# Starting the first two output-projection tiles inside the last head of the GLA and GDN mixers, with the last GDN gate tiles moved earlier

A Trainium2 kernel in raw Bass, reviewed for correctness before it was run.

## The reference

~~~python
import math
import jax, jax.numpy as jnp
from jax import lax
import numpy as np
D_MODEL = 1024
BATCH = 1
SEQ = 512
DEPTH = 2
DEC_BATCH = 8
DEC_SEQ = 16
PAST_LEN = 1024
CHUNK = 64
N_MIXERS = 2
N_GLA_LAYERS = (DEPTH + 1) // 2
N_GDN_LAYERS = DEPTH // 2
DEEPNORM_ALPHA = (2.0 * DEPTH) ** 0.25
DEEPNORM_BETA = (8.0 * DEPTH) ** -0.25
LN_EPS = 1e-5
RMS_EPS = 1e-6
L2_EPS = 1e-6
FFN_RES = 0.5
GLA_HEADS = 4
GLA_DK = D_MODEL // 2 // GLA_HEADS
GLA_DV = D_MODEL // GLA_HEADS
GLA_GATE_RANK = 16
GLA_GATE_TAU = 16.0
GLA_QK_W = GLA_HEADS * GLA_DK
GLA_V_W = GLA_HEADS * GLA_DV
GLA_IN = 2 * GLA_QK_W + 2 * GLA_V_W
GDN_HEAD_DIM = 128
GDN_QK_HEADS = D_MODEL // GDN_HEAD_DIM
GDN_V_HEADS = 2 * GDN_QK_HEADS
GDN_KEY_W = GDN_QK_HEADS * GDN_HEAD_DIM
GDN_VAL_W = GDN_V_HEADS * GDN_HEAD_DIM
GDN_CONV = 4
GDN_CONV_DIM = 2 * GDN_KEY_W + GDN_VAL_W
GDN_IN = GDN_CONV_DIM + GDN_VAL_W + 2 * GDN_V_HEADS
D_FF = ((8 * D_MODEL // 3 + 127) // 128) * 128
kernel_name = 'hybrid_gla_gdn_macaron_stream_step'
def layer_norm(x, g, b):
    xf = x.astype(jnp.float32)
    mu = jnp.mean(xf, -1, keepdims=True)
    var = jnp.mean(jnp.square(xf - mu), -1, keepdims=True)
    return ((xf - mu) * lax.rsqrt(var + LN_EPS) * g + b).astype(x.dtype)
def rms_norm(x, g):
    xf = x.astype(jnp.float32)
    return xf * lax.rsqrt(jnp.mean(xf * xf, -1, keepdims=True) + RMS_EPS) * g
def l2_norm(x):
    xf = x.astype(jnp.float32)
    return xf * lax.rsqrt(jnp.sum(xf * xf, -1, keepdims=True) + L2_EPS)
def swiglu_ffn(x, w_gu, w_d):
    gate, up = jnp.split(x @ w_gu, 2, axis=-1)
    return (jax.nn.silu(gate) * up) @ w_d
def to_chunks(a, chunk):
    b, t = a.shape[:2]
    a = a.reshape((b, t // chunk, chunk) + a.shape[2:])
    return jnp.moveaxis(a, (1, 3), (0, 2))
def from_chunks(a):
    a = jnp.moveaxis(a, (0, 2), (1, 3))
    b, n, c, h, d = a.shape
    return a.reshape(b, n * c, h, d)
def gla_recurrence(q, k, v, log_a, s0, chunk):
    mask = jnp.tril(jnp.ones((chunk, chunk), bool))
    def step(s, inp):
        qc, kc, vc, gc = inp
        bcum = jnp.cumsum(gc, axis=2)
        b_last = bcum[:, :, -1:, :]
        q_dec = qc * jnp.exp(bcum)
        k_inv = kc * jnp.exp(-bcum)
        att = jnp.where(mask, jnp.einsum('bhid,bhjd->bhij', q_dec, k_inv), 0.0)
        o = jnp.einsum('bhij,bhjv->bhiv', att, vc) + jnp.einsum('bhid,bhdv->bhiv', q_dec, s)
        k_end = kc * jnp.exp(b_last - bcum)
        s = jnp.exp(b_last[:, :, 0, :])[..., None] * s + jnp.einsum('bhjd,bhjv->bhdv', k_end, vc)
        return s, o
    f32 = jnp.float32
    xs = (to_chunks(q.astype(f32), chunk), to_chunks(k.astype(f32), chunk),
          to_chunks(v.astype(f32), chunk), to_chunks(log_a.astype(f32), chunk))
    s, o = lax.scan(step, s0.astype(f32), xs)
    return from_chunks(o), s
def gated_delta_recurrence(q, k, v, g, beta, s0, chunk):
    dk = q.shape[-1]
    tril_incl = jnp.tril(jnp.ones((chunk, chunk), bool))
    strict = jnp.tril(jnp.ones((chunk, chunk), bool), -1)
    eye = jnp.eye(chunk, dtype=jnp.float32)
    def step(s, inp):
        qc, kc, vc, gc, bc = inp
        gcum = jnp.cumsum(gc, axis=-1)
        diff = gcum[..., :, None] - gcum[..., None, :]
        decay = jnp.where(tril_incl, jnp.exp(jnp.where(tril_incl, diff, 0.0)), 0.0)
        kb = kc * bc[..., None]
        m = jnp.where(strict, jnp.einsum('bhid,bhjd->bhij', kb, kc) * decay, 0.0)
        rhs = jnp.concatenate([kb * jnp.exp(gcum)[..., None], vc * bc[..., None]], axis=-1)
        sol = lax.linalg.triangular_solve(eye + m, rhs, left_side=True, lower=True, unit_diagonal=True)
        w, u = sol[..., :dk], sol[..., dk:]
        v_new = u - jnp.einsum('bhid,bhdv->bhiv', w, s)
        att = jnp.einsum('bhid,bhjd->bhij', qc, kc) * decay
        o = (jnp.einsum('bhid,bhdv->bhiv', qc * jnp.exp(gcum)[..., None], s)
             + jnp.einsum('bhij,bhjv->bhiv', att, v_new))
        g_last = gcum[..., -1]
        k_end = kc * jnp.exp(g_last[..., None] - gcum)[..., None]
        s = jnp.exp(g_last)[..., None, None] * s + jnp.einsum('bhjd,bhjv->bhdv', k_end, v_new)
        return s, o
    f32 = jnp.float32
    xs = (to_chunks(q.astype(f32), chunk), to_chunks(k.astype(f32), chunk), to_chunks(v.astype(f32), chunk),
          to_chunks(g.astype(f32), chunk), to_chunks(beta.astype(f32), chunk))
    s, o = lax.scan(step, s0.astype(f32), xs)
    return from_chunks(o), s
def gla_mixer(x, s0, w_in, w_a1, w_a2, b_a, norm_g, w_o, chunk):
    b, t, _ = x.shape
    q, k, v, r = jnp.split(x @ w_in, [GLA_QK_W, 2 * GLA_QK_W, 2 * GLA_QK_W + GLA_V_W], axis=-1)
    q = q.reshape(b, t, GLA_HEADS, GLA_DK) * (GLA_DK ** -0.5)
    k = k.reshape(b, t, GLA_HEADS, GLA_DK)
    v = v.reshape(b, t, GLA_HEADS, GLA_DV)
    gate_logits = ((x @ w_a1) @ w_a2 + b_a).astype(jnp.float32)
    log_a = (jax.nn.log_sigmoid(gate_logits) / GLA_GATE_TAU).reshape(b, t, GLA_HEADS, GLA_DK)
    o, s = gla_recurrence(q, k, v, log_a, s0, chunk)
    o = rms_norm(o, norm_g).reshape(b, t, GLA_V_W) * jax.nn.silu(r.astype(jnp.float32))
    return o.astype(x.dtype) @ w_o, s
def gdn_mixer(x, s0, conv_hist, w_in, conv_w, a_log, dt_bias, norm_g, w_o, chunk):
    b, t, _ = x.shape
    qkv, z, a, bt = jnp.split(x @ w_in, [GDN_CONV_DIM, GDN_CONV_DIM + GDN_VAL_W,
                                         GDN_CONV_DIM + GDN_VAL_W + GDN_V_HEADS], axis=-1)
    xp = jnp.concatenate([conv_hist.astype(qkv.dtype), qkv], axis=1)
    conv = xp[:, 0:t] * conv_w[0]
    for j in range(1, GDN_CONV):
        conv = conv + xp[:, j:j + t] * conv_w[j]
    new_hist = xp[:, t:]
    qkv = jax.nn.silu(conv)
    q, k, v = jnp.split(qkv, [GDN_KEY_W, 2 * GDN_KEY_W], axis=-1)
    rep = GDN_V_HEADS // GDN_QK_HEADS
    q = jnp.repeat(l2_norm(q.reshape(b, t, GDN_QK_HEADS, GDN_HEAD_DIM)) * (GDN_HEAD_DIM ** -0.5), rep, axis=2)
    k = jnp.repeat(l2_norm(k.reshape(b, t, GDN_QK_HEADS, GDN_HEAD_DIM)), rep, axis=2)
    v = v.reshape(b, t, GDN_V_HEADS, GDN_HEAD_DIM)
    beta = jax.nn.sigmoid(bt.astype(jnp.float32))
    g = -jnp.exp(a_log) * jax.nn.softplus(a.astype(jnp.float32) + dt_bias)
    o, s = gated_delta_recurrence(q, k, v, g, beta, s0, chunk)
    zg = jax.nn.silu(z.astype(jnp.float32)).reshape(b, t, GDN_V_HEADS, GDN_HEAD_DIM)
    o = (rms_norm(o, norm_g) * zg).reshape(b, t, GDN_VAL_W)
    return o.astype(x.dtype) @ w_o, s, new_hist
def trunk(x, s_gla, s_gdn, conv_hist, ln_g, ln_b, ffn1_w_gu, ffn1_w_d, ffn2_w_gu, ffn2_w_d,
          gla_w_in, gla_w_a1, gla_w_a2, gla_b_a, gla_norm_g, gla_w_o,
          gdn_w_in, gdn_conv_w, gdn_a_log, gdn_dt_bias, gdn_norm_g, gdn_w_o):
    chunk = min(CHUNK, x.shape[1])
    new_gla, new_gdn, new_conv = [], [], []
    for i in range(DEPTH):
        x = layer_norm(DEEPNORM_ALPHA * x + FFN_RES * swiglu_ffn(x, ffn1_w_gu[i], ffn1_w_d[i]), ln_g[i, 0], ln_b[i, 0])
        j = i // N_MIXERS
        if i % N_MIXERS == 0:
            y, s = gla_mixer(x, s_gla[:, j], gla_w_in[j], gla_w_a1[j], gla_w_a2[j], gla_b_a[j],
                             gla_norm_g[j], gla_w_o[j], chunk)
            new_gla.append(s)
        else:
            y, s, c = gdn_mixer(x, s_gdn[:, j], conv_hist[:, j], gdn_w_in[j], gdn_conv_w[j], gdn_a_log[j],
                                gdn_dt_bias[j], gdn_norm_g[j], gdn_w_o[j], chunk)
            new_gdn.append(s)
            new_conv.append(c)
        x = layer_norm(DEEPNORM_ALPHA * x + y, ln_g[i, 1], ln_b[i, 1])
        x = layer_norm(DEEPNORM_ALPHA * x + FFN_RES * swiglu_ffn(x, ffn2_w_gu[i], ffn2_w_d[i]), ln_g[i, 2], ln_b[i, 2])
    return x, jnp.stack(new_gla, 1), jnp.stack(new_gdn, 1), jnp.stack(new_conv, 1)
def setup_inputs(seed: int = 0) -> dict:
    key = jax.random.key(seed)
    ks = jax.random.split(key, 24)
    f32 = jnp.float32
    def nrm(k, shape, scale):
        return jax.random.normal(k, shape, f32) * scale
    dt = jnp.exp(jax.random.uniform(ks[22], (N_GDN_LAYERS, GDN_V_HEADS), f32, math.log(1e-3), math.log(1e-1)))
    return {
        'x_prompt': nrm(ks[0], (BATCH, SEQ, D_MODEL), 1.0),
        'x_sample': nrm(ks[1], (DEC_BATCH, DEC_SEQ, D_MODEL), 1.0),
        'state_gla': nrm(ks[2], (DEC_BATCH, N_GLA_LAYERS, GLA_HEADS, GLA_DK, GLA_DV), 0.5),
        'state_gdn': nrm(ks[3], (DEC_BATCH, N_GDN_LAYERS, GDN_V_HEADS, GDN_HEAD_DIM, GDN_HEAD_DIM), 0.5),
        'state_gdn_conv': nrm(ks[4], (DEC_BATCH, N_GDN_LAYERS, GDN_CONV - 1, GDN_CONV_DIM), 1.0),
        'ln_g': 1.0 + nrm(ks[5], (DEPTH, 3, D_MODEL), 0.02),
        'ln_b': nrm(ks[6], (DEPTH, 3, D_MODEL), 0.02),
        'ffn1_w_gu': nrm(ks[7], (DEPTH, D_MODEL, 2 * D_FF), D_MODEL ** -0.5),
        'ffn1_w_d': nrm(ks[8], (DEPTH, D_FF, D_MODEL), D_FF ** -0.5 * DEEPNORM_BETA),
        'ffn2_w_gu': nrm(ks[9], (DEPTH, D_MODEL, 2 * D_FF), D_MODEL ** -0.5),
        'ffn2_w_d': nrm(ks[10], (DEPTH, D_FF, D_MODEL), D_FF ** -0.5 * DEEPNORM_BETA),
        'gla_w_in': nrm(ks[11], (N_GLA_LAYERS, D_MODEL, GLA_IN), D_MODEL ** -0.5),
        'gla_w_a1': nrm(ks[12], (N_GLA_LAYERS, D_MODEL, GLA_GATE_RANK), D_MODEL ** -0.5),
        'gla_w_a2': nrm(ks[13], (N_GLA_LAYERS, GLA_GATE_RANK, GLA_QK_W), GLA_GATE_RANK ** -0.5),
        'gla_b_a': nrm(ks[14], (N_GLA_LAYERS, GLA_QK_W), 0.1),
        'gla_norm_g': 1.0 + nrm(ks[15], (N_GLA_LAYERS, GLA_DV), 0.02),
        'gla_w_o': nrm(ks[16], (N_GLA_LAYERS, GLA_V_W, D_MODEL), GLA_V_W ** -0.5 * DEEPNORM_BETA),
        'gdn_w_in': nrm(ks[17], (N_GDN_LAYERS, D_MODEL, GDN_IN), D_MODEL ** -0.5),
        'gdn_conv_w': nrm(ks[18], (N_GDN_LAYERS, GDN_CONV, GDN_CONV_DIM), GDN_CONV ** -0.5),
        'gdn_a_log': jnp.log(jax.random.uniform(ks[19], (N_GDN_LAYERS, GDN_V_HEADS), f32, 1.0, 16.0)),
        'gdn_dt_bias': dt + jnp.log(-jnp.expm1(-dt)),
        'gdn_norm_g': 1.0 + nrm(ks[20], (N_GDN_LAYERS, GDN_HEAD_DIM), 0.02),
        'gdn_w_o': nrm(ks[21], (N_GDN_LAYERS, GDN_VAL_W, D_MODEL), GDN_VAL_W ** -0.5 * DEEPNORM_BETA),
    }
def reference(x_prompt, x_sample, state_gla, state_gdn, state_gdn_conv, ln_g, ln_b,
              ffn1_w_gu, ffn1_w_d, ffn2_w_gu, ffn2_w_d,
              gla_w_in, gla_w_a1, gla_w_a2, gla_b_a, gla_norm_g, gla_w_o,
              gdn_w_in, gdn_conv_w, gdn_a_log, gdn_dt_bias, gdn_norm_g, gdn_w_o):
    f32 = jnp.float32
    nb = x_prompt.shape[0]
    zero_gla = jnp.zeros((nb, N_GLA_LAYERS, GLA_HEADS, GLA_DK, GLA_DV), f32)
    zero_gdn = jnp.zeros((nb, N_GDN_LAYERS, GDN_V_HEADS, GDN_HEAD_DIM, GDN_HEAD_DIM), f32)
    zero_conv = jnp.zeros((nb, N_GDN_LAYERS, GDN_CONV - 1, GDN_CONV_DIM), x_prompt.dtype)
    y_prompt, gla_p, gdn_p, conv_p = trunk(
        x_prompt, zero_gla, zero_gdn, zero_conv, ln_g, ln_b, ffn1_w_gu, ffn1_w_d, ffn2_w_gu, ffn2_w_d,
        gla_w_in, gla_w_a1, gla_w_a2, gla_b_a, gla_norm_g, gla_w_o,
        gdn_w_in, gdn_conv_w, gdn_a_log, gdn_dt_bias, gdn_norm_g, gdn_w_o)
    y_sample, gla_s, gdn_s, conv_s = trunk(
        x_sample, state_gla, state_gdn, state_gdn_conv, ln_g, ln_b, ffn1_w_gu, ffn1_w_d, ffn2_w_gu, ffn2_w_d,
        gla_w_in, gla_w_a1, gla_w_a2, gla_b_a, gla_norm_g, gla_w_o,
        gdn_w_in, gdn_conv_w, gdn_a_log, gdn_dt_bias, gdn_norm_g, gdn_w_o)
    return (y_prompt, y_sample, gla_p, gdn_p, conv_p, gla_s, gdn_s, conv_s)
_drawn_inputs = setup_inputs
def setup_inputs(seed=0):
    import zlib
    import numpy as np
    out = dict(_drawn_inputs(seed))
    spreads = {}
    factors = {'gla_norm_g': 8.0, 'gdn_norm_g': 8.0}
    for name, (base, spread) in spreads.items():
        noise = np.random.default_rng([zlib.crc32(name.encode()), seed]).standard_normal(out[name].shape)
        drawn = base * np.exp(spread * noise) if base else spread * noise
        out[name] = __import__('jax').numpy.asarray(drawn.astype(out[name].dtype))
    for name, factor in factors.items():
        out[name] = (out[name] * factor).astype(out[name].dtype)
    return out
~~~

## The kernel before

This version passed the check below.

Parts that the change does not touch are left out, as marked.

~~~python
from contextlib import ExitStack
import numpy as np
import concourse.bass as bass
from concourse import mybir
F32 = mybir.dt.float32
F32R = mybir.dt.float32r
U32 = mybir.dt.uint32
ALU = mybir.AluOpType
ACT = mybir.ActivationFunctionType
P = 128
D = 1024
KT = D // P
SEQ = 512
STREAMS, SLEN = 8, 16
TOK = SEQ + STREAMS * SLEN
TT = TOK // P
HALF = TOK // 2
PT = SEQ // P
DEPTH = 2
D_FF = 2816
FT = D_FF // P
GROUPS = (8, 7, 7)
N_FFN = 2 * DEPTH
GLA_HEADS = 4
GLA_CHUNK = 64
NCK = SEQ // GLA_CHUNK
GATE_TAU = 16.0
RANK = 16
GDN_KH = 8
GDN_VH = 16
CONV = 4
HIST = CONV - 1
XPW = HIST + SEQ + STREAMS * (HIST + SLEN)
XS0 = HIST + SEQ
LEVELS = 7
SMALL = 5
LN_EPS, RMS_EPS, L2_EPS = 1e-5, 1e-6, 1e-6
ALPHA = (2.0 * DEPTH) ** 0.25
NEG = -1.0e30
PLAN = [("ffn", 0), ("gla", 0), ("ffn", 1), ("ffn", 2), ("gdn", 0), ("ffn", 3)]
CH_FFN = 2 * FT + len(GROUPS) * KT
CH_GLA = GLA_HEADS * 6 + KT
CH_GDN = 2 * (GDN_KH // 2 * 6 + KT)
N_CHUNKS = sum({"ffn": CH_FFN, "gla": CH_GLA, "gdn": CH_GDN}[kind] for kind, _ in PLAN)
C_ID, C_ONES, C_L128, C_L64, C_L16, C_BO16 = (P * i for i in range(6))
C_MASK = 6 * P
C_EYE = C_MASK + SMALL * 32
C_M8 = C_EYE + 32
C_MEAN = C_M8 + STREAMS
C_PAR = C_MEAN + 2
C_PCOL = C_MEAN + 8
ROWS = 32
NROW = P // ROWS
N_CONST = C_PCOL + 2 * P
C_NEG128, C_NEG16 = N_CONST, N_CONST + P
N_LOADED = N_CONST + 2 * P
# ... lines 57 to 80 left out
def build(nc, wstream, x_in, consts, ln_cols, w_a1, w_a2, b_a, norm_cols, w_ab, a_dt, conv_w, hist_in,
          gla_s, gdn_s, y_out, gla_p_out, gdn_p_out, hist_out, gla_s_out, gdn_s_out):
    with ExitStack() as ctx:
        def sb(name, shape, dt=F32):
            return ctx.enter_context(nc.sbuf_tensor(name, shape, dt))
# ... lines 86 to 104 left out
        gem = ctx.enter_context(nc.psum_tensor("gem", [P, 2, 2, 512], F32))
        msc = ctx.enter_context(nc.psum_tensor("msc", [P, 4, 512], F32))
# ... lines 107 to 121 left out
        class Signal:
            def __init__(self, name, per=1, by=1, before=0):
                self.sem = ctx.enter_context(nc.semaphore(name))
# ... lines 125 to 134 left out
        def number(T):
            return T.n if isinstance(T, Tile) else T
        def half(T):
            return T // 2 if isinstance(T, int) else T.half
        loaded = [Signal("chunk_loaded_even", by=16), Signal("chunk_loaded_odd", by=16)]
# ... lines 140 to 150 left out
        LN_OF = {("ffn", 0): 0, ("gla", 0): 1, ("ffn", 1): 2, ("ffn", 2): 3, ("gdn", 0): 4, ("ffn", 3): 5}
# ... lines 152 to 160 left out
        N_IN = 4
        def pe_tile(pe, T, par, kts, rh, rl, before=None):
            if not (isinstance(T, int) and T < 2):
                pe.wait_ge(evacuated[par].sem, evacuated[par].at(half(T) - 1))
            pe.wait_ge(lo_ready.sem, lo_ready.at(T))
            for k in range(kts):
                if before:
                    before(k)
                w_hi, w_lo = wh[:, par, k * P:(k + 1) * P], wl[:, par, k * P:(k + 1) * P]
                for n, (w, r) in enumerate(((w_hi, rh), (w_hi, rl), (w_lo, rh))):
                    for s in range(2):
                        mm = pe.matmul(gem[:, par, s, 0:HALF], w, r[:, k, s * HALF:(s + 1) * HALF],
                                       start=(k == 0 and n == 0), stop=(k == kts - 1 and n == 2))
            mm.then_inc(tile_done.sem, tile_done.by)
        def slot(par):
            return gem[:, par, :, 0:HALF]
        def halves(ap):
            return ap.rearrange("p (s n) -> p s n", s=2)
        def act_split(act, T, par):
# ... lines 180 to 183 left out
            if not (isinstance(T, int) and T < 0):
                act.wait_ge(tile_done.sem, tile_done.at(T))
            act.copy(wh[:, par, :], raw[:, par, :]).then_inc(hi_ready.sem, hi_ready.by)
        def loop(eng, n, body, peel_first=False, peel_last=False):
            lo, hi = 0, n
# ... lines 189 to 198 left out
            if peel_last:
                body(n - 1)
        def in_line(n, body):
            for i in range(n):
                body(i)
        def sp_supply(sp):
            with sp.Fori(1, N_CHUNKS // 2) as i:
                for par in range(2):
                    T = tile(0, 2, i, par)
                    sp.wait_ge(lo_ready.sem, lo_ready.at(T) - 2)
                    sp.dma_start(raw[:, par, :], wstream[number(T)]).then_inc(loaded[par].sem, loaded[par].by)
        def pool_supply(pool, first, end):
            def body(i):
                for par in range(2):
                    T = tile(first, 2, i, par)
                    pool.wait_ge(hi_ready.sem, hi_ready.at(T))
                    pool.tensor_tensor(wl[:, par, :], raw[:, par, :], wh[:, par, :].bitcast(F32),
                                              ALU.subtract)\
                       .then_inc(lo_ready.sem, lo_ready.by)
            loop(pool, (end - first) // 2, body)
        gate = view(0, TOK)
# ... lines 220 to 229 left out
        def pe_ffn(pe, occ):
            for g, n, f0, b_up, b_down in ffn_parts(occ):
# ... lines 232 to 236 left out
                in_line(n, up)
                def down(i):
                    for par in range(2):
                        def need(k):
                            if k == 0:
                                pe.wait_ge(hid_lo.sem, hid_lo.at(f0 + n - 2))
# ... lines 243 to 246 left out
        def act_ffn(act, occ):
            for g, n, f0, b_up, b_down in ffn_parts(occ):
                def up(i):
                    T = tile(b_up, 2, i, 0)
                    act.wait_ge(tile_done.sem, tile_done.at(T))
                    act_split(act, T, 0)
                    if not (isinstance(T, int) and T < 2):
                        act.wait_ge(evacuated[1].sem, evacuated[1].at(half(T) - 1))
                    act.activation(halves(gate), slot(0), ACT.Silu).then_inc(evacuated[0].sem, evacuated[0].by)
                    act_split(act, tile(b_up, 2, i, 1), 1)
                loop(act, n, up, peel_first=(occ == 0 and g == 0))
                last = g == len(GROUPS) - 1
                def down(i):
                    for par in range(2):
                        T = tile(b_down, 2, i, par)
# ... lines 262 to 265 left out
        def dve_ffn(dve, occ):
            for g, n, f0, b_up, b_down in ffn_parts(occ):
                def up(i):
                    T = tile(b_up, 2, i, 1)
                    dve.wait_ge(evacuated[0].sem, evacuated[0].at(half(T)))
                    dve.wait_ge(tile_done.sem, tile_done.at(T))
                    if not (isinstance(i, int) and f0 + i < 1):
                        dve.wait_ge(hid_lo.sem, hid_lo.at(f0 + i - 1))
                    dve.tensor_tensor(halves(hid), halves(gate), slot(1), ALU.mult)\
                       .then_inc(evacuated[1].sem, 1)
                    dve.wait_ge(evacuated[1].sem, evacuated[1].at(half(T)))
                    dve.tensor_copy(hh[:, i, :], hid).then_inc(hid_hi.sem, 1)
                    dve.wait_ge(hid_hi.sem, hid_hi.at(f0 + i))
                    dve.tensor_tensor(hl[:, i, :], hid, hh[:, i, :].bitcast(F32), ALU.subtract)\
# ... lines 280 to 285 left out
        def act_square(act, ph, T, par, i):
            k = i * 2 + (KT * LN_OF[ph] + par)
            act.wait_ge(evacuated[par].sem, evacuated[par].at(half(T)))
            if not (isinstance(k, int) and k < 1):
                act.wait_ge(sum_ready.sem, sum_ready.at(k - 1, 1))
            act.activation(zsq, x[:, i * 2 + par, :], ACT.Square).then_inc(sq_ready.sem, sq_ready.by)
        def dve_down(dve, ph, b_down, scale, stats):
            def body(i):
                for par in range(2):
                    T = tile(b_down, 2, i, par)
                    xt = x[:, i * 2 + par, :]
                    dve.wait_ge(tile_done.sem, tile_done.at(T))
                    dve.scalar_tensor_tensor(out=halves(xt), in0=halves(xt), scalar=scale, in1=slot(par),
                                             op0=ALU.mult, op1=ALU.add).then_inc(evacuated[par].sem, 1)
                    if not stats:
                        continue
                    k = i * 2 + (KT * LN_OF[ph] + par)
                    dve.wait_ge(evacuated[par].sem, evacuated[par].at(half(T)))
                    if isinstance(i, int) and i * 2 + par == 0:
                        dve.tensor_copy(zsum, xt).then_inc(sum_ready.sem, sum_ready.by)
# ... lines 306 to 327 left out
        def pe_ln(pe, ph):
            L = LN_OF[ph]
# ... lines 330 to 341 left out
        def act_ln(act, ph):
            L = LN_OF[ph]
# ... lines 344 to 353 left out
        def dve_ln(dve, ph):
            L = LN_OF[ph]
# ... lines 356 to 395 left out
        def xsplit_wait(pe, kind, occ):
            prev = PLAN.index((kind, occ)) - 1
            def need(k, part):
                if prev < 0:
                    pe.wait_ge(start_split.sem, start_split.at(k, part))
# ... lines 401 to 414 left out
        def transposes(pe, out, src, signal):
            for t in range(TT):
                mm = pe.transpose(out[:, col(t)], src[:, col(t)], ident)
            mm.then_inc(signal.sem, signal.by)
        def pe_tile_parts(pe, T, par, parts, need=None):
            if parts[0] == 0:
                if not (isinstance(T, int) and T < 2):
                    pe.wait_ge(evacuated[par].sem, evacuated[par].at(half(T) - 1))
                pe.wait_ge(lo_ready.sem, lo_ready.at(T))
            for k in parts:
                w_hi, w_lo = wh[:, par, col(k)], wl[:, par, col(k)]
# ... lines 426 to 431 left out
            if parts[-1] == KT - 1:
                mm.then_inc(tile_done.sem, tile_done.by)
        def by_column_groups(pe, w):
            for s in range(2):
                for r in range(2):
                    for j in range(NROW):
                        mm = pe.matmul(msc[ROWS * j:ROWS * (j + 1), s, 0:HALF], w[:, NROW * r + j, :],
                                       x[:, NROW * r + j, s * HALF:(s + 1) * HALF], start=r == 0, stop=r == 1,
                                       skip_group_check=True)
            return mm
        def pe_first_pair(pe, kind, occ):
            need, b = xsplit_wait(pe, kind, occ), base[kind, occ]
            for k in range(KT // 2):
                pe_tile_parts(pe, b, 0, [k], need)
                pe_tile_parts(pe, b + 1, 1, [k])
            pe_tile_parts(pe, b, 0, range(KT // 2, KT), need)
            pe_tile_parts(pe, b + 1, 1, range(KT // 2, KT))
        def pe_projection(pe, b_down, ready, last_step):
            def down(i):
                for par in range(2):
                    def need(k):
                        if k == 0:
                            pe.wait_ge(ready.sem, ready.at(last_step - 1, 1))
                        if k == KT - 2:
                            pe.wait_ge(ready.sem, ready.at(last_step, 1))
                    pe_tile(pe, tile(b_down, 2, i, par), par, KT, hh, hl, before=need)
            in_line(KT // 2, down)
        def act_projection(act, ph, b_down, stats):
            def down(i):
                for par in range(2):
                    T = tile(b_down, 2, i, par)
                    act_split(act, T, par)
                    if stats:
                        act_square(act, ph, T, par, i)
            loop(act, KT // 2, down, peel_first=stats, peel_last=(b_down + KT == N_CHUNKS))
        a_in = [view(j * TOK, TOK) for j in range(4)]
        a_z = [view((4 + j) * TOK, TOK) for j in range(2)]
        a_bs, a_e, a_en, a_kd, a_qd, a_ki = (view(j * TOK, TOK) for j in range(6, 12))
        a_og = a_bs
# ... lines 471 to 496 left out
        GLA_ORDER = (4, 5, 0, 1, 2, 3)
        def gla_tile(i, j):
            return tile(base["gla", 0] + 4, 6, i, GLA_ORDER.index(j))
        def pe_gla(pe, occ):
            b = base["gla", 0]
            L = LN_OF["ffn", 0]
# ... lines 503 to 514 left out
                pe.matmul(bank, a_rank[:, col(t)], a_w2, start=True, stop=False)
                pe.matmul(bank, ones[0:1, :], a_b[0:1, :], start=False, stop=True).then_inc(gla["logit_mm"].sem, gla["logit_mm"].by)
                if t:
                    pe_tile_parts(pe, b + 2, 0, range(2 * t - 2, 2 * t))
            first(3)
            def body(i, last=False):
                h = i
                def parts(a, b):
                    for n in range(a, b):
                        j = GLA_ORDER[n // KT]
                        if not (last and j < 4):
                            pe_tile_parts(pe, gla_tile(i, j), n // KT % 2, [n % KT])
                parts(0, 7)
                pe.wait_ge(gla["lah"].sem, gla["lah"].at(h))
                for t in range(TT):
                    mm = pe.matmul(flat[:, col(t)], a_lah[:, t, :], const(C_L64 if t < PT else C_L16),
                                   start=True, stop=True)
                mm.then_inc(gla["bc_mm"].sem, gla["bc_mm"].by)
                parts(7, 9)
                pe.wait_ge(evacuated[0].sem, evacuated[0].at(half(v_tile(i, 2))))
                transposes(pe, pair[1], a_in[2], gla["v_mm"])
                pe.wait_ge(gla["bs"].sem, gla["bs"].at(h))
                pe.wait_ge(evacuated[1].sem, evacuated[1].at(half(v_tile(i, 3))))
                transposes(pe, pair[0], a_in[3], gla["v_mm"])
                parts(9, 14)
# ... lines 540 to 546 left out
                pe.wait_ge(gla["ke"].sem, gla["ke"].at(h))
                pe.wait_ge(gla["att"].sem, gla["att"].at(h))
                for n in range(NCK):
                    t, c = n // 2, n % 2
# ... lines 551 to 588 left out
                    mm = pe.matmul(msc[:, j, :], a_ket[two, PT, :],
                                   a_vx[two, :, :].rearrange("p r n -> p (r n)"), start=True, stop=True)
                mm.then_inc(gla["su_mm"].sem, gla["su_mm"].by)
                parts(43, 48)
                pe.wait_ge(gla["on"].sem, gla["on"].at(h))
                pe.wait_ge(gla["s_new"].sem, gla["s_new"].at(h, 1))
                for d in range(2):
                    for t in range(TT):
                        mm = pe.transpose(pair[d][:, col(t)], a_o[:, t, d * P:(d + 1) * P], ident)
                    mm.then_inc(gla["og_mm"].sem, gla["og_mm"].by)
            in_line(GLA_HEADS - 1, body)
            body(GLA_HEADS - 1, last=True)
            pe_projection(pe, b + GLA_HEADS * 6, gla["split"], GLA_HEADS - 1)
        def v_tile(i, j):
            return tile(base["gla", 0], 6, i, j)
        def gla_loop(eng, body):
            with eng.Fori(0, GLA_HEADS - 1) as i:
                body(i)
            body(GLA_HEADS - 1, last=True)
        def act_gla(act, occ):
            b = base["gla", 0]
            def copy_in(T, par, j):
                act.wait_ge(tile_done.sem, tile_done.at(T))
                act.copy(halves(a_in[j]), slot(par)).then_inc(evacuated[par].sem, evacuated[par].by)
                act_split(act, T, par)
            copy_in(b, 0, 0)
# ... lines 615 to 630 left out
            def body(i, last=False):
                h = i
                def tile_out(n):
# ... lines 634 to 636 left out
                    T = gla_tile(i, j)
                    act.wait_ge(tile_done.sem, tile_done.at(T))
                    if j >= 4:
                        act.activation(halves(a_z[j - 4]), slot(par), ACT.Silu).then_inc(evacuated[par].sem, evacuated[par].by)
                    else:
                        act.copy(halves(a_in[j]), slot(par)).then_inc(evacuated[par].sem, evacuated[par].by)
                    act_split(act, T, par)
                act.dma_start(a_sin.rearrange("p s d n -> p s (d n)"), gla_s[h]).then_inc(a_sld.sem, a_sld.by)
# ... lines 645 to 681 left out
        def dve_gla(dve, occ):
            b = base["gla", 0]
            dve.memset(a_att, 0.0).then_inc(gla["zeroed"].sem, gla["zeroed"].by)
            for t in range(TT):
                dve.wait_ge(gla["logit_act"].sem, gla["logit_act"].at(0, 3 * t + 2))
                dve.scalar_tensor_tensor(out=a_la[:, t, :], in0=msc[:, 2 + t % 2, :], scalar=0.0,
                                                in1=a_abs[:, t % 2, :], op0=ALU.min, op1=ALU.subtract)\
                   .then_inc(gla["la"].sem, gla["la"].by)
            def body(i, last=False):
                h = i
                dve.wait_ge(gla["la"].sem, gla["la"].at(0, TT - 1))
# ... lines 693 to 705 left out
                dve.wait_ge(gla["exp"].sem, gla["exp"].at(h, 1))
                dve.wait_ge(evacuated[1].sem, evacuated[1].at(half(v_tile(i, 1))))
                dve.scalar_tensor_tensor(out=a_qd, in0=a_in[0], scalar=float(P) ** -0.5, in1=a_e,
                                                op0=ALU.mult, op1=ALU.mult)\
# ... lines 710 to 719 left out
                dve.copy_predicated(a_att[:, PT, :], const(C_L16).bitcast(U32), pair[1][:, SEQ:TOK])\
                   .then_inc(gla["att"].sem, gla["att"].by)
                dve.tensor_tensor(a_qm, a_qd[:, SEQ:TOK].unsqueeze(1).broadcast_to([P, 2, P]),
                                  cs[:, C_PCOL:C_PCOL + 2 * P].rearrange("p (r n) -> p r n", r=2), ALU.mult)\
# ... lines 724 to 756 left out
                for d in range(2):
                    dve.wait_ge(gla["og_mm"].sem, gla["og_mm"].at(h, d))
                    dve.wait_ge(evacuated[d].sem, evacuated[d].at(half(gla_tile(i, 4 + d))))
                    if d:
                        dve.wait_ge(gla["split"].sem, gla["split"].at(h, 0))
                    dve.scalar_tensor_tensor(out=a_og, in0=pair[d], scalar=nrm[:, d:d + 1], in1=a_z[d],
                                                    op0=ALU.mult, op1=ALU.mult)\
# ... lines 764 to 768 left out
        def split_hidden(dve, src, slot_pair, d, step, S):
            to = slot_pair * 2 + d
            k = step * 2 + (d + (0 if S is gla else 2 * GLA_HEADS))
            dve.wait_ge(S["og"].sem, S["og"].at(step, d))
            dve.tensor_copy(hh[:, to, :], src).then_inc(split_hi.sem, 1)
            dve.wait_ge(split_hi.sem, k + 1)
            dve.tensor_tensor(hl[:, to, :], src, hh[:, to, :].bitcast(F32), ALU.subtract)\
               .then_inc(S["split"].sem, S["split"].by)
        NU = 2 * TT
        d_in = [view(j * TOK, TOK) for j in range(4)]
        d_xp, d_acc = view(4 * TOK, XPW), view(4 * TOK + XPW, XPW)
        AT = 4 * TOK + 2 * XPW
# ... lines 781 to 809 left out
        GN = ("g", "beta", "eg", "ke", "ngc", "neg_eg", "egl")
        NQ = len(GN)
# ... lines 812 to 827 left out
        TH = TT * GDN_VH
# ... lines 829 to 834 left out
            hq=1, qk_mm=2, sq=NU, ss=1, std=1, rs=2, qt=1, kt=1, v_mm=2, v=2, kq_mm=2, kq=2, kk_mm=1, kk=2, qkm_mm=1,
            qkm=1, dt_mm=2, dt=2, att=2, m=2, ml=2, p_mm=12, p=12, y_mm=12, t=10, u=14, ex=2, cleared=2,
            s_zero=1, ks_mm=PT, km=1, f_mm=1, w=TT, a=TT, ke=TT, tw_mm=TT, vn=TT, o_mm=TT, o=TT, su_mm=PT, state=PT,
            vx=1, ssu_mm=1, s_dec=2, s_new=2, osq=NU, oss=1, ostd=1, ors=1, on=1, og_mm=2, og=2, split=2).items()}
        d_param = Signal("gdn_params_loaded", by=16)
        d_sld = Signal("gdn_state_loaded", by=16)
        d_sst = Signal("gdn_state_stored", per=2, by=16, before=1)
        gdn["og"].before = 2
        conv_step = Signal("conv_step", per=4)
        conv_done = Signal("conv_done")
        conv_act = Signal("conv_silu_done")
        hist_stored = Signal("hist_stored", by=16)
        Z_PARTS = 4 * KT
        LEVEL_PARTS = {1: (18, 19, 21), 2: (21, 22, 24), 3: (24, 25, 26), 4: (26, 27, 28), 5: (28, 29, 30),
                       6: (30, 31, 32)}
        SEQ_PARTS = ((32, 33, 34, 35), (35, 35, 36, 37), (37, 37, 38, 39), (39, 39, 40, 40))
        QUADS = [slice(ROWS * q, ROWS * (q + 1)) for q in range(NROW)]
        def gdn_start(s_half):
            return base["gdn", 0] + 4 + s_half * (4 * 6 + KT)
        def gdn_tile(hf, i, n, last):
            return tile(gdn_start(hf), 6, i, n - 4 if last else n)
        def unit(v, t):
            return TT * v + t
        def units(v, n=TT):
            return slice(TT * v, TT * v + n)
# ... lines 860 to 867 left out
        def pe_gdn(pe, occ):
            b = base["gdn", 0]
            L = LN_OF[PLAN[PLAN.index(("gdn", 0)) - 1]]
# ... lines 871 to 890 left out
                          start=True, stop=True)
            for s in range(STREAMS):
                mm = pe.matmul(msc[:, 3, s * 16:(s + 1) * 16],
                               cs[:, C_M8 + s:C_M8 + s + 1].broadcast_to([P, P]), d_gq[:, 0, PT, :],
                               start=True, stop=True)
            mm.then_inc(gdn["cum_mm"].sem, gdn["cum_mm"].by)
            first(3)
            pe.wait_ge(gdn["neg"].sem, gdn["neg"].at(0))
            pe.wait_ge(gdn["cact"].sem, gdn["cact"].at(0, 2))
            def body(hf, i, last=False):
                s = i + 4 * hf
                def parts(a, b):
                    for n in range(Z_PARTS if last else 0, 6 * KT):
                        if a <= n < b:
                            pe_tile_parts(pe, gdn_tile(hf, i, n // KT, last), n // KT % 2, [n % KT])
                parts(0, 1)
                pe.wait_ge(gdn["og"].sem, gdn["og"].at(s - 1, 0))
                pe.wait_ge(conv_act.sem, conv_act.at(s * 4))
                transposes(pe, pair[0], d_in[0], gdn["qk_mm"])
                pe.wait_ge(gdn["og"].sem, gdn["og"].at(s - 1, 1))
                pe.wait_ge(conv_act.sem, conv_act.at(s * 4 + 1))
                transposes(pe, pair[1], d_in[1], gdn["qk_mm"])
                parts(1, 8)
                for j, free in ((0, gdn["qt"]), (1, gdn["kt"])):
                    pe.wait_ge(conv_act.sem, conv_act.at(s * 4 + 2 + j))
                    pe.wait_ge(free.sem, free.at(s))
                    transposes(pe, pair[j], d_in[2 + j], gdn["v_mm"])
                parts(8, 9)
# ... lines 919 to 998 left out
                for t in range(PT):
# ... lines 1000 to 1026 left out
                    pe.wait_ge(gdn["vn"].sem, gdn["vn"].at(s, t))
                    pe.wait_ge(gdn["att"].sem, gdn["att"].at(s, 1))
                    if t == PT - 1:
                        pe.wait_ge(gdn["w"].sem, gdn["w"].at(s, PT))
# ... lines 1031 to 1056 left out
                        mm = pe.matmul(msc[:, j, 2 * P * v:2 * P * (v + 1)], d_ke[two, v, :],
                                       d_vx[two, v, :, :].rearrange("p r n -> p (r n)"), start=True, stop=True)
                mm.then_inc(gdn["ssu_mm"].sem, gdn["ssu_mm"].by)
                parts(43, 48)
                pe.wait_ge(gdn["on"].sem, gdn["on"].at(s))
                pe.wait_ge(gdn["s_new"].sem, gdn["s_new"].at(s, 1))
                for v in range(2):
                    for t in range(TT):
                        mm = pe.transpose(pair[v][:, col(t)], d_o[:, t, v, :], ident)
                    mm.then_inc(gdn["og_mm"].sem, gdn["og_mm"].by)
            for hf in range(2):
                gdn_in_line(hf, body)
                pe_projection(pe, proj_start(hf), gdn["split"], 4 * hf + 3)
        def proj_start(hf):
            return base["gdn", 0] + (4 + 4 * 6 if hf == 0 else CH_GDN - KT)
        def gdn_in_line(hf, body):
            for i in range(GDN_KH // 2):
                body(hf, i, last=hf == 1 and i == GDN_KH // 2 - 1)
        def act_gdn(act, occ):
            b = base["gdn", 0]
            def conv_in(T, par, tilenum, first):
                act.wait_ge(tile_done.sem, tile_done.at(T))
                if not first:
                    act.wait_ge(conv_done.sem, conv_done.at(tilenum - 1))
                act.copy(d_xp[:, HIST:HIST + HALF], gem[:, par, 0, 0:HALF])
                act.copy(d_xp[:, HIST + HALF:XS0], gem[:, par, 1, 0:SEQ - HALF])
                act.copy(d_xp[:, XS0:XPW].rearrange("p (s n) -> p s n", s=STREAMS)[:, :, HIST:],
                                gem[:, par, 1, SEQ - HALF:HALF].rearrange("p (s n) -> p s n", s=STREAMS))\
                   .then_inc(evacuated[par].sem, evacuated[par].by)
                act_split(act, T, par)
            def conv_out(j, tilenum, freed=None):
# ... lines 1088 to 1117 left out
            def body(hf, i, last=False):
                s = i + 4 * hf
                def conv_end(j):
                    if not last:
                        freed = (gdn["qk_mm"], s, j) if j < 2 else (gdn["v_mm"], s, j - 2)
                        conv_out(j, s * 4 + (4 + j), freed)
                def tile_out(j):
                    T = gdn_tile(hf, i, j, last)
                    if j < 4:
                        if not last:
                            conv_in(T, j % 2, s * 4 + (4 + j), False)
                        return
                    act.wait_ge(tile_done.sem, tile_done.at(T))
                    act.wait_ge(gdn["att"].sem, gdn["att"].at(s, 1))
                    act.activation(halves(d_z[j - 4]), slot(j % 2), ACT.Silu).then_inc(evacuated[j % 2].sem, evacuated[j % 2].by)
                    act_split(act, T, j % 2)
                for j in range(2):
                    act.wait_ge(gdn["qk_mm"].sem, gdn["qk_mm"].at(s, j))
                    for t in range(TT):
                        k = j * TT + t
                        if k:
                            act.wait_ge(gdn["sq"].sem, gdn["sq"].at(s, k - 1))
                        ins = act.activation(d_sqs, pair[j][:, col(t)], ACT.Square, accum_out=d_ss[:, k:k + 1])
                        ins.then_inc(gdn["sq"].sem, gdn["sq"].by)
                act.wait_ge(gdn["ss"].sem, gdn["ss"].at(s))
                act.activation(d_rs, d_ss, ACT.Sqrt).then_inc(gdn["std"].sem, gdn["std"].by)
                tile_out(0)
                for j in range(2):
                    act.wait_ge(gdn["v_mm"].sem, gdn["v_mm"].at(s, j))
                    act.copy(d_vt[:, j], tiles5(pair[j])).then_inc(gdn["v"].sem, gdn["v"].by)
                for j in range(2):
                    act.wait_ge(gdn["kq_mm"].sem, gdn["kq_mm"].at(s, j))
                    act.copy(d_kq[:, 1 - j, :], pair[j]).then_inc(gdn["kq"].sem, gdn["kq"].by)
                act.wait_ge(gdn["qkm_mm"].sem, gdn["qkm_mm"].at(s))
                act.copy(d_qk, pair[1]).then_inc(gdn["qkm"].sem, gdn["qkm"].by)
                for v in range(2):
                    act.wait_ge(gdn["dt_mm"].sem, gdn["dt_mm"].at(s, v))
                    for t in range(TT):
                        ins = act.activation(d_dt[:, unit(v, t), :], pair[v][:, col(t)], ACT.Exp,
                                             bias=num("ngc", t, v))
                    ins.then_inc(gdn["dt"].sem, gdn["dt"].by)
                tile_out(1)
                conv_end(0)
                conv_end(1)
                tile_out(2)
                for v in range(2):
                    act.wait_ge(gdn["t"].sem, gdn["t"].at(s, after(SMALL - 1, v)))
                    for q in QUADS[0:2]:
                        act.copy(t64[q, v, :, q], c_T[q, v, 0:PT, :])
                    for q in QUADS:
                        ins = act.copy(d_U[q, units(v), q], c_U[q, v, :, :])
                    ins.then_inc(gdn["ex"].sem, gdn["ex"].by)
                conv_end(2)
                act.wait_ge(gdn["y_mm"].sem, gdn["y_mm"].at(s, product(LEVELS - 1, 1)))
                act.dma_start(d_sin, gdn_s[s]).then_inc(d_sld.sem, d_sld.by)
                tile_out(3)
                def squares(t):
# ... lines 1175 to 1181 left out
                def from_state(t):
                    ready = gdn["ks_mm"].at(s, t) if t < PT else gdn["f_mm"].at(s)
                    act.wait_ge(gdn["ks_mm" if t < PT else "f_mm"].sem, ready)
                    for v in range(2):
                        src = msc[:, 1, col(v)] if t < PT else msc[:, 2, col(2 + v)]
                        ins = act.activation(d_o[:, t, v, :], src, ACT.Copy, scale=num("eg", t, v))
                    ins.then_inc(gdn["a"].sem, gdn["a"].by)
                def new_values(t):
# ... lines 1190 to 1192 left out
                    ins.then_inc(gdn["vn"].sem, gdn["vn"].by)
                act.wait_ge(gdn["att"].sem, gdn["att"].at(s, 1))
                for t in range(PT):
                    from_state(t)
                    new_values(t)
                    if t:
                        squares(t - 1)
                    if t == 2:
                        conv_end(3)
                from_state(PT)
                new_values(PT)
                squares(3)
                squares(4)
                act.wait_ge(gdn["oss"].sem, gdn["oss"].at(s))
                act.activation(d_ors, d_os, ACT.Sqrt).then_inc(gdn["ostd"].sem, gdn["ostd"].by)
                tile_out(4)
                tile_out(5)
                act.wait_ge(gdn["s_new"].sem, gdn["s_new"].at(s, 1))
                act.dma_start(gdn_s_out[s], d_sin).then_inc(d_sst.sem, d_sst.by)
                act.dma_start(gdn_p_out[s], d_s).then_inc(d_sst.sem, d_sst.by)
            for hf in range(2):
                gdn_in_line(hf, body)
                act_projection(act, ("gdn", 0), proj_start(hf), stats=hf == 1)
        def dve_gdn(dve, occ):
            b = base["gdn", 0]
            def conv(T, par, tilenum, head, j, first=False, taps=range(CONV)):
                if 0 in taps and not first:
                    dve.wait_ge(conv_act.sem, conv_act.at(tilenum - 1))
                seg = d_xp[:, XS0:XPW].rearrange("p (s n) -> p s n", s=STREAMS)
                old = hist[:, head, j * 24:(j + 1) * 24].rearrange("p (s n) -> p s n", s=STREAMS)
                if 0 in taps:
                    dve.tensor_copy(seg[:, :, 0:HIST], old).then_inc(gdn["conv_h"].sem, gdn["conv_h"].by)
                    dve.wait_ge(gdn["conv_h"].sem, gdn["conv_h"].at(tilenum))
                    dve.wait_ge(evacuated[par].sem, evacuated[par].at(half(T)))
                for r in taps:
                    tap = convw[:, head, j * CONV + r:j * CONV + r + 1]
# ... lines 1229 to 1246 left out
            dve.wait_ge(gdn["ab_part"].sem, gdn["ab_part"].at(0))
            dve.tensor_copy(halves(d_ab), msc[:, 0:2, 0:HALF]).then_inc(gdn["ab"].sem, gdn["ab"].by)
            dve.wait_ge(gdn["ab_mm"].sem, gdn["ab_mm"].at(0))
            ab = msc[:, 2, 0:TT * 32].rearrange("p (t n) -> p t n", t=TT)
# ... lines 1251 to 1284 left out
            def body(hf, i, last=False):
# ... lines 1286 to 1332 left out
                def attention(v):
                    dve.tensor_tensor(d_at[:, units(v), :], d_dt[:, units(v), :], qk5, ALU.mult)\
                       .then_inc(gdn["att"].sem, gdn["att"].by)
                def cut(lv, v):
                    dve.wait_ge(gdn["p_mm"].sem, gdn["p_mm"].at(s, product(lv, v)))
# ... lines 1338 to 1388 left out
                def less_old(t):
                    ready = gdn["ks_mm"].at(s, t) if t < PT else gdn["f_mm"].at(s)
                    dve.wait_ge(gdn["ks_mm" if t < PT else "f_mm"].sem, ready)
                    for v in range(2):
                        out, src = (d_w, msc[:, 0, col(v)]) if t < PT else (d_ws, msc[:, 3, col(2 + v)])
# ... lines 1394 to 1408 left out
                        ins = dve.tensor_scalar(d_vx[:, :, r, :], d_vn, cs[:, C_PAR + r:C_PAR + r + 1], None,
                                                ALU.mult)
                    ins.then_inc(gdn["vx"].sem, gdn["vx"].by)
                def new_stream(v):
                    dve.wait_ge(gdn["ssu_mm"].sem, gdn["ssu_mm"].at(s))
                    dve.wait_ge(gdn["s_dec"].sem, gdn["s_dec"].at(s, v))
                    pairs = d_sin[:, v].rearrange("p (j r) n -> p j (r n)", r=2)
                    dve.tensor_tensor(pairs, pairs, msc[:, :, 2 * P * v:2 * P * (v + 1)], ALU.add)\
                       .then_inc(gdn["s_new"].sem, gdn["s_new"].by)
                def gate_outputs(v):
                    dve.wait_ge(gdn["og_mm"].sem, gdn["og_mm"].at(s, v))
                    dve.wait_ge(evacuated[v].sem, evacuated[v].at(half(gdn_tile(hf, i, 4 + v, last))))
                    dve.scalar_tensor_tensor(out=d_og[v], in0=pair[v], scalar=nrm[:, 2:3], in1=d_z[v],
                                             op0=ALU.mult, op1=ALU.mult)\
                       .then_inc(gdn["og"].sem, gdn["og"].by)
                    split_hidden(dve, d_og[v], i, v, s, gdn)
                for t in range(PT):
                    key_ends(t)
                    less_old(t)
                    if t == 0:
                        convolve(3, range(0, 2))
                    if t == 1:
                        convolve(3, range(2, CONV))
                    if t == 2:
                        decay_stream(0)
# ... lines 1434 to 1465 left out
        PE_OF = {"ffn": pe_ffn, "gla": pe_gla, "gdn": pe_gdn}
        ACT_OF = {"ffn": act_ffn, "gla": act_gla, "gdn": act_gdn}
        DVE_OF = {"ffn": dve_ffn, "gla": dve_gla, "gdn": dve_gdn}
# ... lines 1469 to 1575 left out
def kernel(**ins):
# ... lines 1577 to 1609 left out
    args = [nc.dram_tensor(k, v.shape, mybir.dt.from_np(v.dtype), kind="ExternalInput").ap()
            for k, v in arrays.items()]
    args += [nc.dram_tensor(k, s, F32, kind="ExternalOutput").ap() for k, s in outs.items()]
# ... lines 1613 to 1624 left out
~~~

## The change

In the last head of a mixer no next-head input tiles remain, so TensorE has idle slots between the steps of the recurrence. The change fills them with the first six contraction blocks of output-projection tiles 0 and 1, whose inputs come from heads already split into `hh`/`hl`; only blocks 6 and 7 remain for after the last head. In the last GDN head the two gate tiles move to slots 0 to 27, and their Silu goes to `d_in[0]` and `d_in[1]`, which no next head needs. `pe_projection` then resumes the two begun tiles and runs the rest whole.

~~~diff
--- before.py
+++ after.py
@@ -445,18 +445,30 @@
                 pe_tile_parts(pe, b, 0, [k], need)
                 pe_tile_parts(pe, b + 1, 1, [k])
             pe_tile_parts(pe, b, 0, range(KT // 2, KT), need)
             pe_tile_parts(pe, b + 1, 1, range(KT // 2, KT))
-        def pe_projection(pe, b_down, ready, last_step):
-            def down(i):
-                for par in range(2):
-                    def need(k):
-                        if k == 0:
-                            pe.wait_ge(ready.sem, ready.at(last_step - 1, 1))
-                        if k == KT - 2:
-                            pe.wait_ge(ready.sem, ready.at(last_step, 1))
-                    pe_tile(pe, tile(b_down, 2, i, par), par, KT, hh, hl, before=need)
-            in_line(KT // 2, down)
+        def pe_projection_part(pe, b_down, m, k, ready, last_step):
+            T, par = b_down + m, m % 2
+            if k == 0:
+                pe.wait_ge(evacuated[par].sem, evacuated[par].at(half(T) - 1))
+                pe.wait_ge(lo_ready.sem, lo_ready.at(T))
+                pe.wait_ge(ready.sem, ready.at(last_step - 1, 1))
+            if k == KT - 2:
+                pe.wait_ge(ready.sem, ready.at(last_step, 1))
+            w_hi, w_lo = wh[:, par, col(k)], wl[:, par, col(k)]
+            for n, (w, r) in enumerate(((w_hi, hh), (w_hi, hl), (w_lo, hh))):
+                for s in range(2):
+                    mm = pe.matmul(gem[:, par, s, 0:HALF], w, r[:, k, s * HALF:(s + 1) * HALF],
+                                   start=(k == 0 and n == 0), stop=(k == KT - 1 and n == 2))
+            if k == KT - 1:
+                mm.then_inc(tile_done.sem, tile_done.by)
+        def early_parts(n, slots):
+            parts = [(m, k) for m in range(2) for k in range(KT - 2)]
+            return [parts[p] for p in range(len(parts)) if slots[0] + p * (slots[1] - slots[0]) // len(parts) == n]
+        def pe_projection(pe, b_down, ready, last_step, begun):
+            for m in range(KT):
+                for k in range(KT - 2 if begun and m < 2 else 0, KT):
+                    pe_projection_part(pe, b_down, m, k, ready, last_step)
         def act_projection(act, ph, b_down, stats):
             def down(i):
                 for par in range(2):
                     T = tile(b_down, 2, i, par)
@@ -523,8 +535,11 @@
                     for n in range(a, b):
                         j = GLA_ORDER[n // KT]
                         if not (last and j < 4):
                             pe_tile_parts(pe, gla_tile(i, j), n // KT % 2, [n % KT])
+                            continue
+                        for m, k in early_parts(n, (2 * KT, 6 * KT)):
+                            pe_projection_part(pe, b + GLA_HEADS * 6, m, k, gla["split"], h)
                 parts(0, 7)
                 pe.wait_ge(gla["lah"].sem, gla["lah"].at(h))
                 for t in range(TT):
                     mm = pe.matmul(flat[:, col(t)], a_lah[:, t, :], const(C_L64 if t < PT else C_L16),
@@ -597,9 +612,9 @@
                         mm = pe.transpose(pair[d][:, col(t)], a_o[:, t, d * P:(d + 1) * P], ident)
                     mm.then_inc(gla["og_mm"].sem, gla["og_mm"].by)
             in_line(GLA_HEADS - 1, body)
             body(GLA_HEADS - 1, last=True)
-            pe_projection(pe, b + GLA_HEADS * 6, gla["split"], GLA_HEADS - 1)
+            pe_projection(pe, b + GLA_HEADS * 6, gla["split"], GLA_HEADS - 1, True)
         def v_tile(i, j):
             return tile(base["gla", 0], 6, i, j)
         def gla_loop(eng, body):
             with eng.Fori(0, GLA_HEADS - 1) as i:
@@ -843,9 +858,9 @@
         conv_step = Signal("conv_step", per=4)
         conv_done = Signal("conv_done")
         conv_act = Signal("conv_silu_done")
         hist_stored = Signal("hist_stored", by=16)
-        Z_PARTS = 4 * KT
+        LAST_Z = 28
         LEVEL_PARTS = {1: (18, 19, 21), 2: (21, 22, 24), 3: (24, 25, 26), 4: (26, 27, 28), 5: (28, 29, 30),
                        6: (30, 31, 32)}
         SEQ_PARTS = ((32, 33, 34, 35), (35, 35, 36, 37), (37, 37, 38, 39), (39, 39, 40, 40))
         QUADS = [slice(ROWS * q, ROWS * (q + 1)) for q in range(NROW)]
@@ -899,11 +914,18 @@
             pe.wait_ge(gdn["cact"].sem, gdn["cact"].at(0, 2))
             def body(hf, i, last=False):
                 s = i + 4 * hf
                 def parts(a, b):
-                    for n in range(Z_PARTS if last else 0, 6 * KT):
-                        if a <= n < b:
+                    for n in range(a, b):
+                        if not last:
                             pe_tile_parts(pe, gdn_tile(hf, i, n // KT, last), n // KT % 2, [n % KT])
+                            continue
+                        for p in range(2 * KT):
+                            if p * LAST_Z // (2 * KT) == n:
+                                j = 4 + p // KT
+                                pe_tile_parts(pe, gdn_tile(hf, i, j, last), j % 2, [p % KT])
+                        for m, k in early_parts(n, (LAST_Z, 6 * KT)):
+                            pe_projection_part(pe, proj_start(hf), m, k, gdn["split"], s)
                 parts(0, 1)
                 pe.wait_ge(gdn["og"].sem, gdn["og"].at(s - 1, 0))
                 pe.wait_ge(conv_act.sem, conv_act.at(s * 4))
                 transposes(pe, pair[0], d_in[0], gdn["qk_mm"])
@@ -1065,9 +1087,9 @@
                         mm = pe.transpose(pair[v][:, col(t)], d_o[:, t, v, :], ident)
                     mm.then_inc(gdn["og_mm"].sem, gdn["og_mm"].by)
             for hf in range(2):
                 gdn_in_line(hf, body)
-                pe_projection(pe, proj_start(hf), gdn["split"], 4 * hf + 3)
+                pe_projection(pe, proj_start(hf), gdn["split"], 4 * hf + 3, hf == 1)
         def proj_start(hf):
             return base["gdn", 0] + (4 + 4 * 6 if hf == 0 else CH_GDN - KT)
         def gdn_in_line(hf, body):
             for i in range(GDN_KH // 2):
@@ -1127,10 +1149,11 @@
                         if not last:
                             conv_in(T, j % 2, s * 4 + (4 + j), False)
                         return
                     act.wait_ge(tile_done.sem, tile_done.at(T))
-                    act.wait_ge(gdn["att"].sem, gdn["att"].at(s, 1))
-                    act.activation(halves(d_z[j - 4]), slot(j % 2), ACT.Silu).then_inc(evacuated[j % 2].sem, evacuated[j % 2].by)
+                    if not last:
+                        act.wait_ge(gdn["att"].sem, gdn["att"].at(s, 1))
+                    act.activation(halves(d_in[j - 4] if last else d_z[j - 4]), slot(j % 2), ACT.Silu).then_inc(evacuated[j % 2].sem, evacuated[j % 2].by)
                     act_split(act, T, j % 2)
                 for j in range(2):
                     act.wait_ge(gdn["qk_mm"].sem, gdn["qk_mm"].at(s, j))
                     for t in range(TT):
@@ -1155,12 +1178,12 @@
                     for t in range(TT):
                         ins = act.activation(d_dt[:, unit(v, t), :], pair[v][:, col(t)], ACT.Exp,
                                              bias=num("ngc", t, v))
                     ins.then_inc(gdn["dt"].sem, gdn["dt"].by)
-                tile_out(1)
+                tile_out(4 if last else 1)
                 conv_end(0)
                 conv_end(1)
-                tile_out(2)
+                tile_out(5 if last else 2)
                 for v in range(2):
                     act.wait_ge(gdn["t"].sem, gdn["t"].at(s, after(SMALL - 1, v)))
                     for q in QUADS[0:2]:
                         act.copy(t64[q, v, :, q], c_T[q, v, 0:PT, :])
@@ -1204,10 +1227,11 @@
                 squares(3)
                 squares(4)
                 act.wait_ge(gdn["oss"].sem, gdn["oss"].at(s))
                 act.activation(d_ors, d_os, ACT.Sqrt).then_inc(gdn["ostd"].sem, gdn["ostd"].by)
-                tile_out(4)
-                tile_out(5)
+                if not last:
+                    tile_out(4)
+                    tile_out(5)
                 act.wait_ge(gdn["s_new"].sem, gdn["s_new"].at(s, 1))
                 act.dma_start(gdn_s_out[s], d_sin).then_inc(d_sst.sem, d_sst.by)
                 act.dma_start(gdn_p_out[s], d_s).then_inc(d_sst.sem, d_sst.by)
             for hf in range(2):
@@ -1417,9 +1441,10 @@
                        .then_inc(gdn["s_new"].sem, gdn["s_new"].by)
                 def gate_outputs(v):
                     dve.wait_ge(gdn["og_mm"].sem, gdn["og_mm"].at(s, v))
                     dve.wait_ge(evacuated[v].sem, evacuated[v].at(half(gdn_tile(hf, i, 4 + v, last))))
-                    dve.scalar_tensor_tensor(out=d_og[v], in0=pair[v], scalar=nrm[:, 2:3], in1=d_z[v],
+                    dve.scalar_tensor_tensor(out=d_og[v], in0=pair[v], scalar=nrm[:, 2:3],
+                                             in1=d_in[v] if last else d_z[v],
                                              op0=ALU.mult, op1=ALU.mult)\
                        .then_inc(gdn["og"].sem, gdn["og"].by)
                     split_hidden(dve, d_og[v], i, v, s, gdn)
                 for t in range(PT):
~~~

## The check

The check is the build for the chip, then a run in the instruction-level simulator with its race detector on. The run must end, and the outputs must be finite and agree with the reference within bounds. The ways it can end:

A. it passes
B. a data race: two accesses to the same memory (SBUF, PSUM or DRAM) that nothing orders, a PSUM bank conflict among them
C. a semaphore race: a wait that different increments can meet, or an increment or clear that is not ordered with a wait and can change what the wait sees
D. deadlock or hang: instructions wait on each other for ever, whether the build finds the cycle, the simulator stops, or the run times out
E. NaN or inf turns up in an output or on the way
F. wrong values: finite, but they differ from the reference by more than the check allows
G. a read of memory that was never written or still holds another tile's data, or an access out of bounds
H. the build refuses the kernel: no space, an operand or instruction that the hardware rules do not allow, or a check of the builder such as low-precision accumulation
I. the chip stops the program with an error

## The review, before the run

**GLA early parts, tile number (least trust).** `pe_gla` sets `b = base["gla", 0]`, which is 2·22 + 3·8 = 68. The new call sits inside `def parts(a, b)`:

`pe_projection_part(pe, b + GLA_HEADS * 6, m, k, gla["split"], h)`

There `b` is the parameter, the end of the slot range, not the base. The intended T is 92 + m. The actual T is (end of range) + 24 + m, at most 48 + 24 + 1 = 73.

T does not choose data, since `par` comes from `m` and the weights from `wh[:, par, col(k)]`. It only sets two waits at k == 0:
- `lo_ready.at(T)` asks for at most tile 73. At slot 8 PE already waited for tile 91 (the second gate tile), so this wait orders nothing.
- `evacuated[par].at(half(T) - 1)` asks for at most index 35. The proper values are index 45 for both parities, the gate tiles 90 and 91. This also orders nothing.

Can another edge replace them? For `wl[:, 0, :]` of tile 92, the writer is GpSimd: `pool.tensor_tensor(wl[:, par, :], ...)`, signalled only by `lo_ready`. PE's last useful `lo_ready` wait in this head is for tile 91. SP also waits on `lo_ready` before loading tile 94. ACT consumes that load only in the `act_split` of tile 92, after `tile_done` of tile 92, which PE has not yet produced.

So no visible path runs from the Pool write of tile 92 to the PE read at slot 16, and the same holds for tile 93 at slot 32. Both are unordered write/read pairs on SBUF. Slots 7 to 16 may give Pool time to finish, so values might even be right, but the accesses have no happens-before edge.

The PSUM side is weaker too. PE restarts `gem[:, 0]` without its wait for ACT's Silu from `slot(0)`. ACT's later signals may cover it, but those lines are not shown.

**GDN early parts.** The call uses `proj_start(hf)`, which reads `base` directly, so the shadowing does no harm. Gate tiles are base+54 and base+55, and the projection starts at base+56, so numbering is contiguous and parity is even.

**GDN slot order.** Gate parts fall on slots 0 to 12 and 14 to 26. ACT drains them at the old positions of `tile_out(1)` and `tile_out(2)`. The second needs slot 26, in level 4 of `LEVEL_PARTS`. ACT's next signal `ex` follows the level-4 result, so PE should not need it before slot 26. No cycle found.

**`d_in` as gate buffer.** Its readers are the PE transposes. ACT has already waited for `qk_mm` at (s, 0) and (s, 1). An ordinary head overwrites the same buffers in `conv_end(0)` and `conv_end(1)` on that `qk_mm` condition. The dropped `att` wait guarded `d_z`; an explicit `att` wait remains before `from_state`. DVE still waits for `evacuated[v]` of the same tile. Safe.

**`hh`/`hl` readiness.** Early k = 0..5 reads slots 0 to 5, from the three earlier heads, covered by `ready.at(last_step - 1, 1)`. Blocks 6 and 7 wait for `ready.at(last_step, 1)`. Safe in both mixers.

**Counts.** Twelve early parts fall on distinct slots: GLA 16 to 45, GDN 28 to 46. `tile_done` increments only at k = 7, in tile order, and `begun` resumes at k = 6. No part is lost or doubled.

**Accumulation.** The four open groups of the two begun tiles sit in different banks (`par`, `s`). The Trainium skill's page "PSUM — Partial Sum Buffer" says a starting matmul clears written-bits only in its own bank and quadrants, so interleaved work in `msc` does no harm.

**Numerics and shapes.** Same products, same k order, same 320-column halves.

A 5%, B 86%, C 2%, D 2%, E 1%, F 3%, G 1%, H 0%, I 0%.
Forecast: B.

## The result

The version failed with a data race.

~~~text
RaceCondition: Single-core race (core 0)
READ(wl) without proper synchronization with prior op WRITE(wl) which is Pool instruction #140, but this READ is only synchronized with Pool instructions through #139.
Prior Instruction I-162 :  PL TensorTensor wait:S[chunk_hi_ready]>=R[Pool_tmp_159] out=[dt.float32r@wl_set:[[2048, 128], [1, 1024]]] in=[dt.float32@raw_set:[[2048, 128], [1, 1024]], dt.float32@wh_set:[[2048, 128], [1, 1024]]] op=AluOpType.subtract  update:S[chunk_lo_ready]++1
Current Instruction I-11970 :  PE Matmult out=[dt.float32@gem_set:[[2048, 128], [1, 320]]] in=[dt.float32r@hh_set:[[5120, 128], [1, 320]], dt.float32r@wl_set:[[2048, 128], [1, 128]]] start_tensor_calc=False stop_tensor_calc=False tile_size=(128, 128) tile_position=(0, 0) 
~~~

## The repair

A later version passed the same check. Against the failing version:

~~~diff
--- before.py
+++ after.py
@@ -532,19 +532,19 @@
             def body(i, last=False):
                 h = i
                 def parts(a, b):
                     for n in range(a, b):
                         j = GLA_ORDER[n // KT]
                         if not (last and j < 4):
                             pe_tile_parts(pe, gla_tile(i, j), n // KT % 2, [n % KT])
                             continue
                         for m, k in early_parts(n, (2 * KT, 6 * KT)):
-                            pe_projection_part(pe, b + GLA_HEADS * 6, m, k, gla["split"], h)
+                            pe_projection_part(pe, base["gla", 0] + GLA_HEADS * 6, m, k, gla["split"], h)
                 parts(0, 7)
                 pe.wait_ge(gla["lah"].sem, gla["lah"].at(h))
                 for t in range(TT):
                     mm = pe.matmul(flat[:, col(t)], a_lah[:, t, :], const(C_L64 if t < PT else C_L16),
                                    start=True, stop=True)
                 mm.then_inc(gla["bc_mm"].sem, gla["bc_mm"].by)
                 parts(7, 9)
                 pe.wait_ge(evacuated[0].sem, evacuated[0].at(half(v_tile(i, 2))))
                 transposes(pe, pair[1], a_in[2], gla["v_mm"])
~~~

## Why

**The fault.** `pe_gla` opens with `b = base["gla", 0]`, and inside `body` there is `def parts(a, b):`, whose second parameter hides that name. The change put this call inside `parts`:

`pe_projection_part(pe, b + GLA_HEADS * 6, m, k, gla["split"], h)`

The author's formula is right with the outer `b`. With the inner one it adds 24 to the end of a range of slots.

**The arithmetic.** Taking `base` as the running sum of the plan, the GLA mixer starts at tile 2·22 + 3·8 = 68. The last head's gate tiles are 68 + 4 + 6·3 = 90 and 91. The projection starts at 68 + 24 = 92. No range ends beyond 48, so `T` is at most 48 + 24 + 1 = 73.

In `pe_projection_part`, `T` is used only at k == 0, in two waits. The data operands come from `m` and `k`: `par = m % 2`, `wh[:, par, col(k)]` and `r[:, k, ...]`. So the matmuls name the right buffers and only the synchronisation is wrong.

**The order of events.**
- At slot 8 PE begins tile 91, and `pe_tile_parts` waits for `lo_ready.at(T)` with T = 91.
- At slot 16 `early_parts` yields (0, 0). The wait `pe.wait_ge(lo_ready.sem, lo_ready.at(T))` asks for a tile long since ready and is met at once.
- PE then reads the low half of the chunk in `wl[:, 0, :]`, which Pool rewrites for tile 92 and announces only through `lo_ready`.

**The message.** The reader has `hh` and `wl` as inputs, so it is the third product, `(w_lo, hh)`. The writer is the Pool subtract that updates `chunk_lo_ready`. PE is ordered "only synchronized with Pool instructions through #139", one short of the writer #140. That one-instruction gap fits PE having waited for tile 91 and needing tile 92. `start_tensor_calc=False` is also right for this product even at k == 0, since only n == 0 starts the group.

**The repair.** It changes one expression, to `base["gla", 0] + GLA_HEADS * 6`. The waits become `lo_ready.at(92)` and `lo_ready.at(93)`, and `evacuated[par].at(45)` for both parities. The first pair orders Pool's writes of `wl` before PE's reads. The second orders ACT's drain of tiles 90 and 91 before the new groups in `gem`, whether or not another wait already did. This is a cure: the missing edge from Pool now exists.

Everything else in the change stands unaltered in the passing version: `early_parts`, `begun`, the earlier GDN gate tiles, `d_in` as gate buffer and the dropped `att` wait. None of it caused this failure. The GDN call used `proj_start(hf)`, which reads `base` itself.

**Not settled.** The message gives no `m` or `k`, so placing it at slot 16 rests on the code order. It does not show whether the wrong `evacuated` wait would have raised a report of its own, or whether tile 93 would have. Nor does it show what values the failing version would have produced.

## On a chip

The fault is real on a chip in principle: the Trainium skill's page "Trainium Architecture — The Big Picture" says engines run in parallel and synchronise only through semaphores, and no wait in the code shown holds these early reads until Pool has written this chunk. If Pool were late, PE would multiply by the old or half-written contents of `wl` and give wrong sums in the low-order correction without an error. No chip run is shown, and the spare time before slot 16 might hide it.

## The review in hindsight

The forecast was right in letter, line and mechanism. The deciding step was asking which `b` the call sees: "There `b` is the parameter, the end of the slot range, not the base." The second step was to ask what `T` is for, which ruled out wrong operands and left only two empty waits. The third was to look for another edge from Pool and find that PE's last useful `lo_ready` wait was for tile 91, which is consistent with the message's "through #139".

Two small gaps remain. The review did not trace `wh`, which ACT writes and which the same part reads before `wl`. It also gave the PSUM restart as "weaker too" without settling it. The tool stopped at the `wl` read, in the third product, so the earlier products of that part raised nothing before it.

## What to carry to other kernels

When a call is moved into a nested function, check every free name in its arguments against that function's parameters. A single-letter name may be rebound there and still give a plausible integer. Where a number feeds only wait thresholds, a value that is too small breaks neither shapes nor operands: the wait can be met too early. So work out the threshold with real numbers and compare it with the last wait that the same engine already passed on that semaphore.
